# A change to a kernel

A Trainium2 kernel in Tile for eight cores. Each change is traced through the code before it is run; then its result is given, and at the end why.

## The inputs

From the reference program:

~~~python
D_MODEL = 1024
BATCH = 1
SEQ = 1024
DEPTH = 1
DILATED_PATTERNS = ((128, 1), (512, 4), (2048, 16))
N_GROUPS = len(DILATED_PATTERNS)
HEADS_PER_GROUP = 4
N_HEADS_A = N_GROUPS * HEADS_PER_GROUP
HEAD_DIM = 128
QKV_WIDTH = N_HEADS_A * HEAD_DIM
ATTN_OUT = HEADS_PER_GROUP * HEAD_DIM
CONV_DIM = D_MODEL
CONV_WIDTH = 31
D_FF = 2816
FFN_CONV_WIDTH = 3
N_BUCKETS = 32
MAX_DISTANCE = 2048
IN_WIDTH = 3 * QKV_WIDTH + 2 * CONV_DIM + 2 * D_MODEL
RMS_EPS = 1e-6
LN_EPS = 1e-5
NEG_INF = -1e30
kernel_name = "hybrid_dilated_attn_conformer_convffn"
_drawn_inputs = setup_float32
def setup_float32(seed: int = 0) -> dict:
    key = jax.random.key(0)
    ks = jax.random.split(key, 24)
    f32 = jnp.float32
    nrm = lambda k, shape, scale: jax.random.normal(k, shape, f32) * scale
    gain = lambda k, shape: 1.0 + 0.05 * jax.random.normal(k, shape, f32)
    return {
        "x": jax.random.normal(ks[0], (BATCH, SEQ, D_MODEL), f32),
        "w_in": nrm(ks[1], (DEPTH, D_MODEL, IN_WIDTH), D_MODEL ** -0.5),
        "b_gate": nrm(ks[2], (DEPTH, 2 * D_MODEL), 0.02),
        "rel_bias": nrm(ks[3], (N_BUCKETS, N_HEADS_A), 0.5),
        "w_attn_out": nrm(ks[4], (DEPTH, ATTN_OUT, D_MODEL), ATTN_OUT ** -0.5),
        "conv_dw_w": nrm(ks[5], (DEPTH, CONV_WIDTH, CONV_DIM), CONV_WIDTH ** -0.5),
        "conv_dw_b": nrm(ks[6], (DEPTH, CONV_DIM), 0.02),
        "conv_ln_g": gain(ks[7], (DEPTH, CONV_DIM)),
        "conv_ln_b": nrm(ks[8], (DEPTH, CONV_DIM), 0.02),
        "conv_pw_w": nrm(ks[9], (DEPTH, CONV_DIM, D_MODEL), CONV_DIM ** -0.5),
        "w_out": nrm(ks[10], (DEPTH, D_MODEL, D_MODEL), D_MODEL ** -0.5),
        "norm_mix_pre": gain(ks[11], (DEPTH, D_MODEL)),
        "norm_mix_post": gain(ks[12], (DEPTH, D_MODEL)),
        "norm_ffn_pre": gain(ks[13], (DEPTH, D_MODEL)),
        "norm_ffn_post": gain(ks[14], (DEPTH, D_MODEL)),
        "w_up": nrm(ks[15], (DEPTH, D_MODEL, 2 * D_FF), D_MODEL ** -0.5),
        "ffn_conv_w": nrm(ks[16], (DEPTH, FFN_CONV_WIDTH, 2 * D_FF), FFN_CONV_WIDTH ** -0.5),
        "ffn_conv_b": nrm(ks[17], (DEPTH, 2 * D_FF), 0.02),
        "w_down": nrm(ks[18], (DEPTH, D_FF, D_MODEL), D_FF ** -0.5),
    }
def setup_float32(seed=0):
    import zlib
    import numpy as np
    out = dict(_drawn_inputs(seed))
    spreads = {}
    factors = {'b_gate': 8.0, 'conv_ln_b': 3.492, 'ffn_conv_b': 3.476}
    for name, (base, spread) in spreads.items():
        noise = np.random.default_rng([zlib.crc32(name.encode()), seed]).standard_normal(out[name].shape)
        drawn = base * np.exp(spread * noise) if base else spread * noise
        out[name] = __import__('jax').numpy.asarray(drawn.astype(out[name].dtype))
    for name, factor in factors.items():
        out[name] = (out[name] * factor).astype(out[name].dtype)
    return out
def setup_inputs():
    return {k: jnp.asarray(v).astype(jnp.bfloat16) for k, v in setup_float32(0).items()}
~~~

## The kernel

This version passes the check below.

~~~python
from contextlib import ExitStack
import math
import numpy as np
import ml_dtypes
import concourse.bass as bass
import concourse.tile as tile
import concourse.replica_groups as rgs
from concourse import mybir
BF = mybir.dt.bfloat16
F32 = mybir.dt.float32
ACT = mybir.ActivationFunctionType
ALU = mybir.AluOpType
AX = mybir.AxisListType
GROUPS = [list(range(8))]
P = 128
K8 = 8
TK = 130
ARMS = 512
NPE = 13
NDV = 13
NPO = 5
NE = 5
TAGS = {
    "wglu": "xs_b", "crecv": "an", "ohs": "w_ao", "bc": "w_pw0", "tg": "sendC", "xo_h": "cs", "xo_tok": "t1", "g_post": "cs",
    "x1": "recv_c", "mixed": "hoT", "x1t": "sq", "fin": "tz", "h2": "zc", "h2n": "hoT", "nmu2": "rv", "var": "rv",
    "wd0": "w_g0", "wd1": "w_g1", "wd2": "w_g2", "wd3": "w_g3", "wd4": "w_pw0", "wd5": "w_pw1",
    "fu": "th", "accP": "th", "every0": "w_ao", "every1": "w_o0", "ft": "accD", "dg": "pT1", "R": "pe1", "hN": "xs_a", "jk0": "pe0", "jk1": "pe1",
    "wu0": "wu0", "wu1": "hT", "wu2": "xs_b", "wu3": "wk", "wu4": "wv", "wu5": "xs_a", "wu6": "wq", "wu7": "diag",
    "wu8": "wu0", "wu9": "hT", "wu10": "xs_b",
    "ac0": "qT", "ac1": "kT", "ac2": "kv0", "ad0": "vt", "ad1": "pT0", "ad2": "pT1", "ge0": "B", "ge1": "cn", "ge2": "sendC",
}
BUFS = {"sq": 2, "rv": 2}
XN = ("pe0", "pe1", "pT0", "pT1")
XW = 640
def input_shard_spec():
    return {}
def _bucket(d):
    me = 16
    df = np.maximum(d, 1).astype(np.float32)
    large = me + (np.log(df / np.float32(me)) / np.float32(math.log(2048 / me)) * np.float32(16)).astype(np.int32)
    large = np.minimum(large, 31)
    return np.where(d < me, d, large)
def _onehot():
    tab = np.zeros((33, 5 * XW), np.float32)
    for t in range(5):
        for y in range(XW):
            dl = 511 - y
            if t == 0:
                d, r = 2 * dl, 1
            elif t == 1:
                d, r = 2 * dl - 1, 1
            elif t == 2:
                d, r = 2 * dl + 1, 1
            elif t == 3:
                d, r = 2 * dl, 4
            else:
                d, r = 2 * dl, 16
            ok = d >= 0 and d % r == 0 and d // r <= 128
            tab[int(_bucket(np.array([d]))[0]) if ok else 32, t * XW + y] = 1.0
    return tab.astype(ml_dtypes.bfloat16)
def kernel(tc, ins, outs):
    nc = tc.nc
    V, S, T, G, Q = nc.vector, nc.scalar, nc.tensor, nc.gpsimd, nc.sync
    st = ExitStack()
    pid = nc.partition_id()
    par = pid % 2
    oth = (pid + 1) % 2
    slot = pid // 2
    x = ins["x"]
    w_in = ins["w_in"][0]
    out = outs[0][0]
    ident_c = nc.inline_tensor(np.eye(128).astype(ml_dtypes.bfloat16), name="ident_c")
    rev_c = nc.inline_tensor(np.eye(128)[::-1].astype(ml_dtypes.bfloat16), name="rev_c")
    oh_c = nc.inline_tensor(_onehot(), name="oh_c")
    hm = np.ones((8, 128), np.float32)
    hm[0] = 0.0
    hm_c = nc.inline_tensor(hm, name="hm_c")
    dram = st.enter_context(tc.tile_pool(name="dr", bufs=1, space=bass.MemoryType.DRAM))
    sb = st.enter_context(tc.tile_pool(name="sb", bufs=1))
    def mk(shape, dt, name, tag=None, bufs=1):
        return sb.tile(list(shape), dt, name=name, tag=TAGS.get(name, tag or name), bufs=BUFS.get(TAGS[name], 1) if name in TAGS else bufs)
    hT = mk([P, K8, 512], BF, name="hT")
    wq3 = [mk([P, K8, 3, P], BF, name="w" + c) for c in "qkv"]
    diag = mk([P, NPE, P], BF, name="diag")
    cn = mk([P, 30 + 1024], BF, name="cn")
    B = mk([P, 1408], BF, name="B")
    ident = mk([P, P], BF, name="ident")
    rev = mk([P, P], BF, name="rev")
    vecA = mk([P, 8], F32, name="vecA")
    vecB = mk([P, 32], F32, name="vecB")
    ones = mk([P, P], BF, name="ones")
    vecT = mk([P, 232], F32, name="vecT")
    xoT = mk([P, K8, TK], BF, name="xoT")
    hoT = mk([P, K8, TK], BF, name="hoT")
    recv_c = mk([P, K8, TK], BF, name="recv_c")
    recv_a = mk([P, K8, 65], BF, name="recv_a")
    hmask = mk([P, 1], F32, name="hmask")
    V.memset(ones[:], 1.0 / 1024)
    I32 = mybir.dt.int32
    MAGIC = float(0x5F3759DF)
    HS = math.sqrt(0.375)
    def rsqrt(out, v, n, name):
        y = mk([P, n], F32, name="qy" + name, tag="qy" + str(n), bufs=2)
        a = mk([P, n], F32, name="qa" + name, tag="qa" + str(n), bufs=2)
        V.tensor_scalar(out=y[:].bitcast(I32), in0=v.bitcast(I32), scalar1=-0.5, scalar2=MAGIC, op0=ALU.mult, op1=ALU.add)
        V.scalar_tensor_tensor(out=a[:], in0=y[:], scalar=HS, in1=y[:], op0=ALU.mult, op1=ALU.mult)
        V.tensor_tensor(out=a[:], in0=a[:], in1=v, op=ALU.mult)
        V.scalar_tensor_tensor(out=a[:], in0=a[:], scalar=-HS * 10.0 / 3.0, in1=a[:], op0=ALU.add, op1=ALU.mult)
        V.scalar_tensor_tensor(out=out, in0=a[:], scalar=1.875, in1=y[:], op0=ALU.add, op1=ALU.mult)
    st.enter_context(tc.manual_schedule(engines={mybir.EngineType.PE, mybir.EngineType.Activation, mybir.EngineType.DVE, mybir.EngineType.SP}))
    def rows(ap):
        return ap.rearrange("(r c) -> r c", c=P)
    xr = x[0].rearrange("(l two) d -> two l d", two=2)
    xs = mk([P, 4, 1024], BF, name="xs_a")
    wglu = mk([P, K8, 2, 2 * P], BF, name="wglu")
    wv = w_in[:, 0:4608].rearrange("(k p) (s j c) -> j p k s c", p=P, s=9, j=4)
    wg = w_in[:, 4608:6656].rearrange("(k p) (s j c) -> j p k s c", p=P, s=2, j=4)
    vec0 = mk([8, P], BF, name="vec0")
    vec1 = mk([32, P], BF, name="vec1")
    vec2 = mk([128, P], BF, name="vec2")
    vec3 = mk([96, P], BF, name="vec3")
    rbj = mk([33, 3], BF, name="rbj")
    xo_tok = mk([P, 1024], BF, name="xo_tok")
    xo_h = mk([2, 1024], BF, name="xo_h")
    ohs = mk([33, 4 * XW], BF, name="ohs")
    bc = mk([1, 4 * XW], BF, name="bc")
    big = []
    def ld(out, in_, depth=4):
        n = int(np.prod(out.shape[1:]))
        if n >= 2048:
            h = out.shape[1] // 2
            ld(out[:, 0:h, :], in_[:, 0:h, :], depth)
            ld(out[:, h:2 * h, :], in_[:, h:2 * h, :], depth)
            return
        d = Q.dma_start(out=out, in_=in_)
        if len(big) >= depth:
            tc.add_manual_dep(d.ins, big[-depth].ins.name, mybir.DependencyInfo(mybir.DependencyClass.Sync, mybir.DependencyReason.DATA), reason="bound the load backlog")
        big.append(d)
    S.dma_start(out=ident[:], in_=ident_c[:])
    S.dma_start(out=vec0[:], in_=rows(ins["norm_mix_pre"][0]))
    for n in range(4):
        ld(out=xs[:, n, :], in_=xr[bass.ds(par, 1), n * P:(n + 1) * P, :].rearrange("o l d -> (o l) d"))
    for h in range(4):
        for s in (1, 0):
            ld(out=wglu[:, 2 * h:2 * h + 2, s, :], in_=wg[bass.ds(slot, 1), :, 2 * h:2 * h + 2, s, :].rearrange("o p k c -> (o p) k c"), depth=5)
    glu_last = big[-1]
    for s in (6, 7, 8, 3, 0, 4, 1, 5, 2):
        ld(out=wq3[s // 3][:, :, s % 3, :], in_=wv[bass.ds(slot, 1), :, :, s, :].rearrange("o p k c -> (o p) k c"))
    V.memset(rbj[:], -1e30)
    G.dma_start(out=rbj[0:32, :], in_=ins["rel_bias"].rearrange("b (g j) -> j b g", j=4)[bass.ds(slot, 1), :, :].rearrange("o b g -> (o b) g"), allow_slow_non_contiguous=True)
    gl = G.dma_start(out=rev[:], in_=rev_c[:])
    tc.add_manual_dep(gl.ins, glu_last.ins.name, mybir.DependencyInfo(mybir.DependencyClass.Sync, mybir.DependencyReason.DATA), reason="the GLU weights go first")
    G.dma_start(out=ohs[:, 0:XW], in_=oh_c[:, 0:XW])
    G.dma_start(out=ohs[:, XW:2 * XW], in_=oh_c[:, :].rearrange("b (t y) -> t b y", t=5)[bass.ds(par + 1, 1), :, :].rearrange("o b y -> (o b) y"))
    G.dma_start(out=ohs[:, 2 * XW:4 * XW], in_=oh_c[:, 3 * XW:5 * XW])
    G.dma_start(out=vec1[1:32, :], in_=ins["conv_dw_w"][0].rearrange("t (j c) -> j t c", c=P)[bass.ds(pid, 1), :, :].rearrange("o t c -> (o t) c"))
    G.dma_start(out=vec1[0:1, :], in_=rows(ins["conv_dw_b"][0])[bass.ds(pid, 1), :])
    wz = mk([P, 512], BF, name="wz")
    V.memset(wz[:], 0.0)
    def warm(n, pw_):
        for _ in range(n):
            T.matmul(pw_[:], lhsT=wz[:, 0:P], rhs=wz[:], start=True, stop=True)
    ps_cm = tc.tile_pool(name="ps", bufs=1, space=bass.MemoryType.PSUM)
    ps = ps_cm.__enter__()
    def mm_ps(shape=(P, 512), dt=F32):
        return ps.tile(list(shape), dt, name="mm", tag="mm", bufs=3)
    def tr_ps(shape):
        return ps.tile(list(shape), BF, name="tr", tag="tr", bufs=1)
    tv = mm_ps([P, 8], BF)
    T.transpose(tv[:], vec0[:], ident[0:8, 0:8])
    V.tensor_copy(out=vecA[:], in_=tv[:])
    gpre = vecA[:, 0:8]
    lng = vecT[:, 0:8]
    lnb = vecT[:, 8:16]
    gpost = vecT[:, 16:24]
    bgate = vecT[:, 24:40]
    gffn = vecT[:, 40:48]
    fcw = vecT[:, 48:180]
    fcb = vecT[:, 180:224]
    dww = vecB[:, 1:32]
    dwb = mk([P, 1], F32, name="dwb")
    def vec1_cm():
        tv1 = mm_ps([P, 32], BF)
        T.transpose(tv1[:], vec1[:], ident[0:32, 0:32])
        V.tensor_scalar(out=vecB[:], in0=tv1[:], scalar1=0.5, scalar2=None, op0=ALU.mult)
        V.tensor_copy(out=dwb[:], in_=tv1[:, 0:1])
        for t0, t1_ in ((0, 6), (6, NPE)):
            G.tensor_tensor(out=diag[:, t0:t1_, :], in0=ident[:].unsqueeze(1).to_broadcast([P, t1_ - t0, P]),
                            in1=dww[:, t0:t1_].unsqueeze(2).to_broadcast([P, t1_ - t0, P]), op=ALU.mult)
    scr = dram.tile([1, 4 * XW], BF, name="scr")
    cuts = sorted(set(range(0, 4 * XW, 512)) | set(range(0, 4 * XW, XW)) | {4 * XW})
    bps = {}
    def bias_mm(h):
        bps[h] = ps.tile([P, 1536], F32, name="bps", tag="sp", bufs=1)
        for a, b in zip(cuts, cuts[1:]):
            if (a >= 1536) == (h == 1):
                g = (0, 0, 1, 2)[a // XW]
                T.matmul(bps[h][0:1, a - 1536 * h:b - 1536 * h], lhsT=rbj[:, g:g + 1], rhs=ohs[:, a:b], start=True, stop=True, skip_group_check=True)
    def bias_ev(h):
        a, b = ((0, 1536), (1536, 4 * XW))[h]
        S.copy(out=bc[0:1, a:b], in_=bps[h][0:1, 0:b - a])
    def bias_st():
        S.dma_start(out=scr[:], in_=bc[:])
    def bias_ld():
        for (c, t, tt) in ((0, 0, 1), (256, 1, 1), (512, 2, 2), (896, 3, 3)):
            n = 128 * (tt + 1)
            off = t * XW + 511 - 128 * tt - 127
            a0 = scr[0, off:off + n]
            Q.dma_start(out=B[:, c:c + n], in_=bass.AP(a0.tensor, a0.offset, [[1, P], [1, n]]))
    G.dma_start(out=xo_tok[:], in_=x[0][bass.ds(pid * 128, 128), :])
    G.dma_start(out=xo_h[:], in_=x[0][bass.ds(((pid + 7) % 8) * 128 + 126, 2), :])
    V.memset(vec2[:], 0.0)
    G.dma_start(out=vec2[0:8, :], in_=rows(ins["conv_ln_g"][0]))
    G.dma_start(out=vec2[8:16, :], in_=rows(ins["conv_ln_b"][0]))
    G.dma_start(out=vec2[16:24, :], in_=rows(ins["norm_mix_post"][0]))
    G.dma_start(out=vec2[24:40, :], in_=rows(ins["b_gate"][0]))
    G.dma_start(out=vec2[40:48, :], in_=rows(ins["norm_ffn_pre"][0]))
    fw = ins["ffn_conv_w"][0].flatten().rearrange("(r c) -> r c", c=P)
    G.dma_start(out=vec2[48:128, :], in_=fw[0:80, :])
    G.dma_start(out=vec3[0:52, :], in_=fw[80:132, :])
    G.dma_start(out=vec3[52:96, :], in_=rows(ins["ffn_conv_b"][0]))
    G.dma_start(out=hmask[:], in_=hm_c[:].rearrange("r (p o) -> r p o", o=1)[bass.ds(pid, 1), :, :].rearrange("r p o -> (r p) o"), allow_slow_non_contiguous=True)
    epsT = mk([P, 1], F32, name="epsT")
    V.memset(epsT[:], 1e-6)
    ssx = mk([P, 4], F32, name="ssx")
    rsx = mk([P, 4], F32, name="rsx")
    def sumsq(n, e):
        junk = mk([P, 1024], BF, name="junk", tag=XN[n % 4])
        if e is V:
            V.tensor_tensor_reduce(out=junk[:], in0=xs[:, n, :], in1=xs[:, n, :], op0=ALU.mult, op1=ALU.add, scale=1.0 / 1024, scalar=0.0, accum_out=ssx[:, n:n + 1])
        else:
            S.activation(out=junk[:], in_=xs[:, n, :], func=ACT.Square, scale=1.0 / 32, accum_out=ssx[:, n:n + 1])
    def rstd4():
        S.activation(out=rsx[:], in_=ssx[:], func=ACT.Abs_reciprocal_sqrt, bias=epsT[:])
    PG = {}
    c2 = mk([P, 2, 512], BF, name="c2")
    crecv = mk([P, 512], BF, name="crecv")
    kvr = mk([P, 2, 512], BF, name="kvr")
    cn2 = cn[:, 30:30 + 1024].rearrange("p (l two) -> p two l", two=2)
    tgs = {}
    def glu_ev1(b):
        pv, pg = PG[b]
        tg = tgs[b] = mk([P, 512], BF, name="tg", tag="tg", bufs=2)
        V.tensor_tensor(out=pg[:], in0=pg[:], in1=R[:], op=ALU.mult)
        S.activation(out=tg[:], in_=pg[:], func=ACT.Tanh, scale=0.5)
    def glu_ev2(b):
        pv, pg = PG[b]
        V.scalar_tensor_tensor(out=c2[:, b, :], in0=tgs[b][:], scalar=1.0, in1=pv[:], op0=ALU.add, op1=ALU.mult)
        V.tensor_tensor(out=c2[:, b, :], in0=c2[:, b, :], in1=R[:], op=ALU.mult)
    cc_cm = tc.collective(replica_groups=GROUPS, shared_outs=[crecv[:], kvr[:], recv_c[:], recv_a[:]], sems=4)
    cc = cc_cm.__enter__()
    def pair_send(i, dst, src_of):
        for arm in tc.SwitchCoreId([mybir.EngineType.Pool], n=ARMS):
            rank = arm.logical % 8
            phys = rgs.logical_to_physical_core_id(arm.logical - rank + (rank ^ 1), arm.node_id_4)
            mask = rgs.get_dma_mask_from_physical(arm.pa.phys, phys)
            assert bin(mask).count("1") == 16
            to = rgs.CoreAddress.from_physical(phys)
            cc.remote_dma(dst, src_of(rank % 2), remote_sem=cc.sems[i], pid=to.pnc, routing_id=to.rid, dma_engine_mask=mask)
        cc.wait_inc(cc.sems[i], 16, acquire=[dst])
    def a2a(i, dst, src):
        inc = cc.remote_dma_broadcast_einops(dst, src, remote_sem=cc.sems[i], rearrange="R p S f -> S p R f")
        cc.wait_inc(cc.sems[i], inc, acquire=[dst])
    qT = mk([P, 3, 512], BF, name="qT")
    kT = mk([P, 2, 512], BF, name="kT")
    kv0 = mk([P, 2, 512], BF, name="kv0")
    vt = mk([P, 2, 4, P], BF, name="vt")
    def kproj(g):
        pk = mm_ps()
        for k in range(8):
            T.matmul(pk[:], lhsT=wq3[1][:, k, g, :], rhs=hN[:, k, :], start=(k == 0), stop=(k == 7))
        S.copy(out=kv0[:, 0, :] if g == 0 else kT[:, g - 1, :], in_=pk[:])
    def qproj(g):
        pq = mm_ps()
        for k in range(8):
            T.matmul(pq[:], lhsT=wq3[0][:, k, g, :], rhs=hN[:, k, :], start=(k == 0), stop=(k == 7))
        S.mul(out=qT[:, g, :], in_=pq[:], mul=float(128 ** -0.5))
    def vproj(n):
        pvv = mm_ps()
        for k in range(8):
            T.matmul(pvv[:, 0:384], lhsT=hT[:, k, n * P:(n + 1) * P], rhs=wq3[2][:, k, :, :], start=(k == 0), stop=(k == 7))
        S.activation(out=kv0[:, 1, n * P:(n + 1) * P], in_=pvv[:, 0:128], func=ACT.Copy, scale=rsx[:, n:n + 1])
        S.activation(out=vt[:, :, n, :], in_=pvv[:, 128:384].rearrange("p (g c) -> p g c", g=2), func=ACT.Copy, scale=rsx[:, n:n + 1])
    V.memset(cn[:, 0:30], 0.0)
    pre = mk([P, 1], F32, name="pre")
    S.activation(out=pre[:], in_=epsT[:], func=ACT.Abs_reciprocal_sqrt)
    sumsq(0, S)
    sumsq(1, V)
    sumsq(2, S)
    tpa = ps.tile([P, 6, 512], BF, name="tpa", tag="sp", bufs=1)
    tpb = mm_ps([P, 2, 512], BF)
    tk = [tpb[:, k, :] for k in range(2)] + [tpa[:, k, :] for k in range(6)]
    for n in range(4):
        for k in range(8):
            T.transpose(tk[k][:, n * P:(n + 1) * P], xs[:, n, k * P:(k + 1) * P], ident[:])
    sumsq(3, S)
    rstd4()
    for k in (2, 5):
        S.activation(out=hT[:, k, :], in_=tk[k], func=ACT.Copy, scale=gpre[:, k:k + 1])
    def hev(k):
        V.tensor_scalar(out=hT[:, k, :], in0=tk[k], scalar1=gpre[:, k:k + 1], scalar2=None, op0=ALU.mult)
    for k in (0, 1, 3, 4):
        hev(k)
    dg = mk([P, 4, P], BF, name="dg")
    for n in range(4):
        V.tensor_scalar(out=dg[:, n, :], in0=ident[:], scalar1=rsx[:, n:n + 1], scalar2=1024.0, op0=ALU.mult, op1=ALU.mult)
    for k in (6, 7):
        hev(k)
    R = mk([P, 512], BF, name="R")
    pg0 = ps.tile([P, 512], F32, name="pg", tag="tr", bufs=1)
    pv0 = ps.tile([P, 512], F32, name="pv", tag="po", bufs=1)
    pg1 = mm_ps()
    pv1 = mm_ps()
    PG[0], PG[1] = (pv0, pg0), (pv1, pg1)
    def glu_mm(pp, k, s, b):
        T.matmul(pp[:], lhsT=wglu[:, k, s, b * P:(b + 1) * P], rhs=hT[:, k, :], start=(k == 0), stop=(k == 7))
    for k in range(8):
        glu_mm(pg0, k, 1, 0)
        glu_mm(pv0, k, 0, 0)
        glu_mm(pg1, k, 1, 1)
        if k == 5:
            pR = mm_ps()
            T.matmul(pR[:], lhsT=ones[:], rhs=dg[:].rearrange("p n c -> p (n c)"), start=True, stop=True)
            S.copy(out=R[:], in_=pR[:])
    for k in range(8):
        glu_mm(pv1, k, 0, 1)
    hN = mk([P, K8, 512], BF, name="hN")
    wup = ins["w_up"][0].rearrange("(k p) (s c) -> p k s c", p=P, s=2)
    wdn = ins["w_down"][0].rearrange("(k p) c -> p k c", p=P)
    WU, WD = {}, {}
    def load_up(j, b0, nb):
        w = mk([P, K8, 2, nb * P], BF, name="wu%d" % j)
        for s in range(2):
            for h in range(nb // 2):
                ld(out=w[:, :, s, h * 256:(h + 1) * 256], in_=wup[:, :, s, b0 * P + h * 256:b0 * P + (h + 1) * 256])
        for b in range(nb):
            WU[b0 + b] = (w, b * P)
    def load_down(j):
        nb = min(4, 22 - 4 * j)
        w = mk([P, nb, 1024], BF, name="wd%d" % j)
        for h in range(0, nb, 2):
            ld(out=w[:, h:h + 2, :], in_=wdn[:, 4 * j + h:4 * j + h + 2, :])
        for b in range(nb):
            WD[4 * j + b] = w[:, b, :]
    def tiles(n):
        tl = []
        lo = max(0, n - 1)
        for kk in range(lo, n + 1):
            tl.append((0, 0, kk, 0 + kk - (n - 1), 0))
        for kk in range(lo, n + 1):
            tl.append((0, 1, kk, 2 + kk - (n - 1), 3))
        for kk in range(max(0, n - 2), n + 1):
            tl.append((1, 2, kk, 4 + kk - (n - 2), 1))
        for kk in range(0, n + 1):
            tl.append((2, 3, kk, 7 + kk - (n - 3), 2))
        return tl
    KK = {0: kv0[:, 0, :], 1: kvr[:, 0, :], 2: kT[:, 0, :], 3: kT[:, 1, :]}
    VV = {0: lambda t: kv0[:, 1, t * P:(t + 1) * P], 3: lambda t: kvr[:, 1, t * P:(t + 1) * P],
          1: lambda t: vt[:, 0, t, :], 2: lambda t: vt[:, 1, t, :]}
    SP, PEX, RL, PT, NT = {}, {}, {}, {}, {}
    def scores(n):
        tl = tiles(n)
        sp = ps.tile([P, 1536], F32, name="sp", tag="sp", bufs=1)
        def runs(key):
            r = []
            for i, e in enumerate(tl):
                if r and i % 4 != 0 and key(tl[i - 1], e):
                    r[-1][1] += 1
                else:
                    r.append([i, 1])
            return r
        for i, c in runs(lambda a, b: b[3] == a[3] + 1):
            T.matmul(sp[:, i * P:(i + c) * P], lhsT=rev[:], rhs=B[:, tl[i][3] * P:(tl[i][3] + c) * P],
                     start=(i % 4 == 0), stop=False, skip_group_check=True)
        for i, c in runs(lambda a, b: b[1] == a[1] and b[2] == a[2] + 1):
            g, kr, kk = tl[i][0], tl[i][1], tl[i][2]
            T.matmul(sp[:, i * P:(i + c) * P], lhsT=qT[:, g, n * P:(n + 1) * P], rhs=KK[kr][:, kk * P:(kk + c) * P],
                     start=False, stop=True, skip_group_check=True)
        W = len(tl) * P
        nm = mk([P, 1], F32, name="nm", tag="nm", bufs=2)
        SP[n], NT[n] = sp, nm
        V.tensor_reduce(out=nm[:], in_=sp[:, 0:W], axis=AX.X, op=ALU.max, negate=True)
    def sexp(n):
        sp, nm, W = SP[n], NT[n], len(tiles(n)) * P
        pe = mk([P, 1408], BF, name="pe", tag="pe%d" % (n % 2))
        l = mk([P, 1], F32, name="l", tag="l", bufs=2)
        S.activation(out=pe[:, 0:W], in_=sp[:, 0:W], func=ACT.Exp, bias=nm[:], scale=1.0, accum_out=l[:])
        PEX[n], RL[n] = pe, l
    def pscale(n):
        W = len(tiles(n)) * P
        rl = mk([P, 1], F32, name="rl", tag="rl", bufs=2)
        V.reciprocal(out=rl[:], in_=RL[n][:])
        V.tensor_scalar(out=PEX[n][:, 0:W], in0=PEX[n][:, 0:W], scalar1=rl[:], scalar2=None, op0=ALU.mult)
    def ptr(n):
        nt = len(tiles(n))
        pT = mk([P, 11, P], BF, name="pT", tag="pT%d" % (n % 2))
        PT[n] = pT
        h = (nt + 1) // 2
        for c0, c1, w in ((0, h, 0), (h, nt, 1)):
            tp = tr_ps([P, K8, P]) if w == 0 else mm_ps([P, K8, P], BF)
            for i in range(c0, c1):
                T.transpose(tp[:, i - c0, :], PEX[n][:, i * P:(i + 1) * P], ident[:])
            if w == 0 or n != 1:
                S.copy(out=pT[:, c0:c1, :], in_=tp[:, 0:c1 - c0, :])
            else:
                V.tensor_copy(out=pT[:, c0:c1, :], in_=tp[:, 0:c1 - c0, :])
    def pvm(n):
        tl = tiles(n)
        nt = len(tl)
        po = ps.tile([P, P], F32, name="po", tag="po", bufs=1)
        for i, e in enumerate(tl):
            T.matmul(po[:], lhsT=VV[e[4]](e[2]), rhs=PT[n][:, i, :], start=(i == 0), stop=(i == nt - 1))
        (S.copy if n >= 2 else V.tensor_copy)(out=sendA[:, 2 * n:2 * n + 2, 1:65], in_=po[:].rearrange("p (r i) -> p r i", r=2))
    def conv(h):
        pc = mm_ps()
        for t in range(NPE):
            T.matmul(pc[:], lhsT=diag[:, t, :], rhs=cn[:, h * 512 + t:h * 512 + t + 512], start=(t == 0), stop=(t == NPE - 1))
        return pc
    def conv_ev(h, pc):
        V.scalar_tensor_tensor(out=sendC[:, 4 * h:4 * h + 4, 2:TK], in0=pc[:].rearrange("p (r i) -> p r i", r=4), scalar=dwb[:],
                               in1=accD[:, h * 512:(h + 1) * 512].rearrange("p (r i) -> p r i", r=4), op0=ALU.add, op1=ALU.add)
    def taps(a, b):
        for t in range(a, b):
            src = cn[:, t:t + 1024]
            if t == NPE:
                V.tensor_scalar(out=accD[:], in0=src, scalar1=dww[:, t:t + 1], scalar2=None, op0=ALU.mult)
            else:
                V.scalar_tensor_tensor(out=accD[:], in0=src, scalar=dww[:, t:t + 1], in1=accD[:], op0=ALU.mult, op1=ALU.add)
    def par_view(ap, q):
        return ap.rearrange("p (m two) -> p two m", two=2)[:, bass.ds(q, 1), :].rearrange("p o m -> p (o m)")
    def half_taps(a, b, mine):
        for t in range(a, b):
            q = par if mine == (t % 2 == 0) else oth
            o, src = par_view(accD[:], q), par_view(cn[:, t:t + 1024], q)
            if mine and t <= NPE + 1:
                V.tensor_scalar(out=o, in0=src, scalar1=dww[:, t:t + 1], scalar2=None, op0=ALU.mult)
            else:
                V.scalar_tensor_tensor(out=o, in0=src, scalar=dww[:, t:t + 1], in1=o, op0=ALU.mult, op1=ALU.add)
    ptn = [NPE + NDV]
    def ptap():
        t = ptn[0]
        ptn[0] += 1
        for h in range(2):
            hs = slice(h * 512, h * 512 + 512)
            src = cn[:, t + h * 512:t + h * 512 + 512]
            if t == NPE + NDV:
                S.activation(out=accP[:, hs], in_=src, func=ACT.Copy, scale=dww[:, t:t + 1])
            else:
                tp_ = mk([P, 512], F32, name="tp_", tag=("zc", "tz", "cs", "t1")[2 * (t % 2) + h])
                S.activation(out=tp_[:], in_=src, func=ACT.Copy, scale=dww[:, t:t + 1])
                G.tensor_tensor(out=accP[:, hs], in0=accP[:, hs], in1=tp_[:], op=ALU.add)
    def rstd_cm(pq, eps, name):
        v = mk([P, TK], F32, name="rv" + name, tag="rv", bufs=2)
        V.tensor_scalar(out=v[:], in0=pq, scalar1=eps, scalar2=None, op0=ALU.add)
        r = mk([P, TK], BF, name="rr" + name, tag="rr", bufs=2)
        rsqrt(r[:], v[:], TK, name)
        return r
    def rstd_act(pq, name):
        r = mk([P, TK], BF, name="rr" + name, tag="rr", bufs=2)
        S.activation(out=r[:], in_=pq, func=ACT.Abs_reciprocal_sqrt, bias=epsT[:])
        return r
    def bcast(r):
        return r[:].unsqueeze(1).to_broadcast([P, K8, TK])
    def ownprep1():
        tpo = tr_ps([P, K8, P])
        for k in range(8):
            T.transpose(tpo[:, k, :], xo_tok[:, k * P:(k + 1) * P], ident[:])
        S.copy(out=xoT[:, :, 2:TK], in_=tpo[:])
        tph = mm_ps([P, K8, P], BF)
        for k in range(8):
            T.transpose(tph[:, k, 0:2], xo_h[:, k * P:(k + 1) * P], ident[0:2, 0:2])
        S.activation(out=xoT[:, :, 0:2], in_=tph[:, :, 0:2], func=ACT.Copy, scale=hmask[:])
        sq = mk([P, K8, TK], BF, name="sq", tag="sq", bufs=2)
        S.activation(out=sq[:], in_=xoT[:], func=ACT.Square)
        return sq
    def ownprep1b():
        for k in range(8):
            S.activation(out=hoT[:, k, :], in_=xoT[:, k, :], func=ACT.Copy, scale=gpre[:, k:k + 1])
    def ownprep2(sq):
        pq = mm_ps()
        for k in range(8):
            T.matmul(pq[:, 0:TK], lhsT=ones[:], rhs=sq[:, k, :], start=(k == 0), stop=(k == 7))
        r0 = rstd_cm(pq[:, 0:TK], 1e-6, "0")
        V.tensor_tensor(out=hoT[:], in0=hoT[:], in1=bcast(r0), op=ALU.mult)
    def gate(o0, o1):
        for o in range(o0, o1):
            pg = mm_ps()
            for k in range(8):
                T.matmul(pg[:, 0:TK], lhsT=w_g[o // 4][:, k, (o % 4) * P:(o % 4 + 1) * P], rhs=hoT[:, k, :], start=(k == 0), stop=(k == 7))
            S.activation(out=th[:, o, :], in_=pg[:, 0:TK], func=ACT.Tanh, bias=bgate[:, o:o + 1], scale=0.5)
    def ln1():
        sqc = mk([P, K8, TK], BF, name="sqc", tag="sq", bufs=2)
        S.activation(out=sqc[:], in_=recv_c[:], func=ACT.Square)
        return sqc
    def ln1b(sqc):
        pm = mm_ps()
        for k in range(8):
            T.matmul(pm[:, 0:TK], lhsT=ones[:], rhs=recv_c[:, k, :], start=(k == 0), stop=(k == 7))
        pq2 = mm_ps()
        for k in range(8):
            T.matmul(pq2[:, 0:TK], lhsT=ones[:], rhs=sqc[:, k, :], start=(k == 0), stop=(k == 7))
        S.copy(out=mub[:], in_=pm[:, 0:TK])
        V.tensor_copy(out=mu[:], in_=pm[:, 0:TK])
        nmu2 = mk([P, TK], F32, name="nmu2")
        V.scalar_tensor_tensor(out=nmu2[:], in0=mu[:], scalar=-1.0, in1=mu[:], op0=ALU.mult, op1=ALU.mult)
        var = mk([P, TK], F32, name="var")
        V.scalar_tensor_tensor(out=var[:], in0=pq2[:, 0:TK], scalar=1e-5, in1=nmu2[:], op0=ALU.add, op1=ALU.add)
        lnv.append(var)
    lnv = []
    def lnr1():
        V.tensor_tensor(out=zc[:], in0=recv_c[:], in1=bcast(mub), op=ALU.subtract)
    def lnr2():
        rsqrt(rc[:], lnv[0][:], TK, "c")
    def ln2():
        for hs in (slice(0, 4), slice(4, 8)):
            V.tensor_tensor(out=zc[:, hs, :], in0=zc[:, hs, :], in1=rc[:].unsqueeze(1).to_broadcast([P, 4, TK]), op=ALU.mult)
        for k in (6, 7):
            S.activation(out=zc[:, k, :], in_=zc[:, k, :], func=ACT.Identity, scale=lng[:, k:k + 1], bias=lnb[:, k:k + 1])
        for h in range(2):
            for k in range(4 * h, 4 * h + 4 - 2 * h):
                V.tensor_scalar(out=zc[:, k, :], in0=zc[:, k, :], scalar1=lng[:, k:k + 1], scalar2=lnb[:, k:k + 1], op0=ALU.mult, op1=ALU.add)
            S.activation(out=tz[:, 4 * h:4 * h + 4, :], in_=zc[:, 4 * h:4 * h + 4, :], func=ACT.Tanh)
    def ln3(h):
        hs = slice(4 * h, 4 * h + 4)
        V.scalar_tensor_tensor(out=cs[:, hs, :], in0=tz[:, hs, :], scalar=1.0, in1=zc[:, hs, :], op0=ALU.add, op1=ALU.mult)
    def an_cp():
        V.tensor_copy(out=an[:].rearrange("p s (i two) -> p s two i", two=2), in_=recv_a[:].rearrange("p (s two) i -> p s two i", two=2))
    def pw():
        for b0 in (0, 3, 6):
            b1 = min(8, b0 + 3)
            py = mm_ps((P, 3, TK))
            for h in range(2):
                for o in range(b0, b1):
                    for k in range(4 * h, 4 * h + 4):
                        T.matmul(py[:, o - b0, :], lhsT=w_pw[k // 4][:, k % 4, o * P:(o + 1) * P], rhs=cs[:, k, :],
                                 start=(k == 0 and o == b0), stop=(k == 7), skip_group_check=True)
            if b0 == 3:
                an_cp()
            V.scalar_tensor_tensor(out=t1[:, b0:b1, :], in0=th[:, 8 + b0:8 + b1, :], scalar=1.0, in1=py[:, 0:b1 - b0, :], op0=ALU.add, op1=ALU.mult)
    glu_ev1(0)
    glu_ev1(1)
    glu_ev2(0)
    glu_ev2(1)
    pair_send(0, crecv[:], lambda p: c2[:, 1 - p, :])
    sendA = mk([P, 8, 65], BF, name="sendA")
    sendC = mk([P, 8, TK], BF, name="sendC")
    V.memset(sendA[:, 0, 0:1], 0.0)
    V.memset(sendC[:, 0, 0:2], 0.0)
    S.copy(out=cn2[:, bass.ds(par, 1), :].rearrange("p o l -> p (o l)"), in_=c2[:, bass.ds(par, 1), :].rearrange("p o l -> p (o l)"))
    bias_mm(0)
    bias_ev(0)
    vec1_cm()
    vproj(0)
    for k in range(8):
        V.tensor_tensor(out=hN[:, k, :], in0=hT[:, k, :], in1=R[:], op=ALU.mult)
    accD = mk([P, 1024], F32, name="accD")
    half_taps(NPE, NPE + NE, True)
    vproj(1)
    bias_mm(1)
    bias_ev(1)
    bias_st()
    vproj(2)
    S.copy(out=cn2[:, bass.ds(oth, 1), :].rearrange("p o l -> p (o l)"), in_=crecv[:])
    vproj(3)
    kproj(0)
    w_g = [mk([P, K8, 512], BF, name="w_g%d" % i) for i in range(4)]
    w_pw = [mk([P, 4, 1024], BF, name="w_pw%d" % i) for i in range(2)]
    w_ao = mk([P, 4, 1024], BF, name="w_ao")
    w_o = [mk([P, 4, 1024], BF, name="w_o%d" % i) for i in range(2)]
    wgt = w_in[:, 6656:8704].rearrange("(k p) c -> p k c", p=P)
    for i in range(4):
        for h in range(2):
            ld(out=w_g[i][:, 4 * h:4 * h + 4, :], in_=wgt[:, 4 * h:4 * h + 4, i * 512:(i + 1) * 512])
        if i == 0:
            bias_ld()
    for i in range(2):
        for h in range(2):
            ld(out=w_pw[i][:, 2 * h:2 * h + 2, :], in_=ins["conv_pw_w"][0].rearrange("(k p) c -> p k c", p=P)[:, 4 * i + 2 * h:4 * i + 2 * h + 2, :])
    for h in range(2):
        ld(out=w_ao[:, 2 * h:2 * h + 2, :], in_=ins["w_attn_out"][0].rearrange("(k p) c -> p k c", p=P)[:, 2 * h:2 * h + 2, :])
    for i in range(2):
        for h in range(2):
            ld(out=w_o[i][:, 2 * h:2 * h + 2, :], in_=ins["w_out"][0].rearrange("(k p) c -> p k c", p=P)[:, 4 * i + 2 * h:4 * i + 2 * h + 2, :])
    for j in range(3):
        load_up(j, 2 * j, 2)
    half_taps(NPE, NPE + NE, False)
    taps(NPE + NE, NPE + 6)
    pair_send(1, kvr[:], lambda p: kv0[:])
    accP = mk([P, 1024], F32, name="accP")
    ptap()
    qproj(0)
    ptap()
    sq0 = ownprep1()
    mu = mk([P, TK], F32, name="mu")
    mub = mk([P, TK], BF, name="mub")
    rc = mk([P, TK], BF, name="rc")
    kproj(1)
    ptap()
    taps(NPE + 6, NPE + 8)
    tvc = tr_ps([P, 224])
    T.transpose(tvc[:, 0:128], vec2[:], ident[:])
    T.transpose(tvc[:, 128:224], vec3[:], ident[0:96, 0:96])
    V.tensor_copy(out=vecT[:, 0:224], in_=tvc[:])
    gffb = mk([P, 8], BF, name="gffb")
    V.tensor_copy(out=gffb[:], in_=tvc[:, 40:48])
    V.tensor_scalar(out=vecT[:, 0:40], in0=vecT[:, 0:40], scalar1=0.5, scalar2=None, op0=ALU.mult)
    qproj(1)
    ownprep1b()
    ownprep2(sq0)
    kproj(2)
    ptap()
    qproj(2)
    ptap()
    for j in (3, 4):
        load_up(j, 2 * j, 2)
    taps(NPE + 8, NPE + 10)
    scores(0)
    sexp(0)
    pc0 = conv(0)
    taps(NPE + 10, NPE + 12)
    scores(1)
    sexp(1)
    pscale(0)
    taps(NPE + 12, NPE + NDV)
    V.tensor_tensor(out=accD[:], in0=accD[:], in1=accP[:], op=ALU.add)
    th = mk([P, 16, TK], BF, name="th")
    cs = mk([P, K8, TK], BF, name="cs")
    t1 = mk([P, K8, TK], BF, name="t1")
    zc = mk([P, K8, TK], BF, name="zc", tag="zc", bufs=1)
    tz = mk([P, K8, TK], BF, name="tz", tag="tz", bufs=1)
    conv_ev(0, pc0)
    pc1 = conv(1)
    ptr(0)
    conv_ev(1, pc1)
    V.tensor_copy(out=sendC[:, 1:8, 0:2], in_=sendC[:, 0:7, 128:130])
    a2a(2, recv_c[:], sendC[:])
    pscale(1)
    pvm(0)
    gate(0, 2)
    scores(2)
    ptr(1)
    gate(2, 4)
    sexp(2)
    pvm(1)
    gate(4, 6)
    load_down(0)
    sqc = ln1()
    pscale(2)
    scores(3)
    ln1b(sqc)
    ptr(2)
    gate(6, 7)
    sexp(3)
    pvm(2)
    lnr1()
    pscale(3)
    lnr2()
    gate(7, 9)
    ptr(3)
    load_down(1)
    load_up(5, 10, 2)
    gate(9, 11)
    pvm(3)
    S.copy(out=sendA[:, 1:8, 0:1], in_=sendA[:, 0:7, 64:65])
    a2a(3, recv_a[:], sendA[:])
    cc_cm.__exit__(None, None, None)
    ln2()
    gate(11, 14)
    ln3(0)
    ln3(1)
    gate(14, 16)
    S.activation(out=pre[:], in_=epsT[:], func=ACT.Abs_reciprocal_sqrt)
    load_down(2)
    load_up(6, 12, 2)
    load_up(7, 14, 2)
    load_down(3)
    an = mk([P, 4, TK], BF, name="an")
    pw()
    g_post = mk([P, 1024], BF, name="g_post")
    Q.dma_start(out=g_post[:], in_=ins["norm_ffn_post"][0:1, :].to_broadcast([P, 1024]))
    mixed = mk([P, K8, TK], BF, name="mixed")
    t2 = mk([P, K8, TK], BF, name="t2", tag="tz", bufs=1)
    for b0 in (0, 3, 6):
        b1 = min(8, b0 + 3)
        py = mm_ps((P, 3, TK))
        for o in range(b0, b1):
            for k in range(4):
                T.matmul(py[:, o - b0, :], lhsT=w_ao[:, k, o * P:(o + 1) * P], rhs=an[:, k, :], start=(k == 0), stop=(k == 3))
        V.scalar_tensor_tensor(out=t2[:, b0:b1, :], in0=th[:, b0:b1, :], scalar=1.0, in1=py[:, 0:b1 - b0, :], op0=ALU.add, op1=ALU.mult)
        V.tensor_tensor(out=mixed[:, b0:b1, :], in0=t1[:, b0:b1, :], in1=t2[:, b0:b1, :], op=ALU.add)
    ones4 = mk([P, P], BF, name="ones4")
    V.memset(ones4[:], 0.25 / 1024)
    wm = ps.tile([P, 512], F32, name="warm", tag="tr", bufs=1)
    pr = ps.tile([P, 512], F32, name="pr", tag="po", bufs=1)
    po2 = [mm_ps() for b in range(3)]
    sqo = mk([P, K8, TK], BF, name="sqo", tag="sq", bufs=2)
    for b in range(3):
        b0, b1 = 3 * b, min(8, 3 * b + 3)
        for ks in (range(6), range(6, 8)):
            for o in range(b0, b1):
                for k in ks:
                    T.matmul(po2[b][:, (o - b0) * TK:(o - b0 + 1) * TK], lhsT=w_o[k // 4][:, k % 4, o * P:(o + 1) * P], rhs=mixed[:, k, :],
                             start=(k == 0 and o == b0), stop=(k == 7), skip_group_check=True)
        S.activation(out=sqo[:, b0:b1, :], in_=po2[b][:, 0:(b1 - b0) * TK].rearrange("p (o t) -> p o t", t=TK), func=ACT.Square)
        for o in range(b0, b1):
            V.tensor_scalar(out=t1[:, o, :], in0=po2[b][:, (o - b0) * TK:(o - b0 + 1) * TK], scalar1=gpost[:, o:o + 1], scalar2=None, op0=ALU.mult)
        V.tensor_scalar(out=t1[:, b0:b1, 0:2], in0=t1[:, b0:b1, 0:2], scalar1=hmask[:], scalar2=None, op0=ALU.mult)
    for k in range(8):
        T.matmul(pr[:, 0:TK], lhsT=ones4[:], rhs=sqo[:, k, :], start=(k == 0), stop=(k == 7))
    warm(9, wm)
    r1 = rstd_act(pr[:, 0:TK], "1")
    x1 = mk([P, K8, TK], BF, name="x1")
    sq2 = mk([P, K8, TK], BF, name="sq2", tag="sq", bufs=2)
    h2 = mk([P, K8, TK], BF, name="h2", tag="zc", bufs=1)
    HS2 = (slice(0, 4), slice(4, 8))
    rb = r1[:].unsqueeze(1).to_broadcast([P, 4, TK])
    for hs in HS2:
        V.tensor_tensor(out=t1[:, hs, :], in0=t1[:, hs, :], in1=rb, op=ALU.mult)
    for hs in HS2:
        V.tensor_tensor(out=x1[:, hs, :], in0=t1[:, hs, :], in1=xoT[:, hs, :], op=ALU.add)
        S.activation(out=sq2[:, hs, :], in_=x1[:, hs, :], func=ACT.Square)
    for hs in HS2:
        V.tensor_tensor(out=h2[:, hs, :], in0=x1[:, hs, :], in1=gffb[:, hs].unsqueeze(2).to_broadcast([P, 4, TK]), op=ALU.mult)
    RAW = 2
    h2n = mk([P, K8, TK], BF, name="h2n")
    every = [mk([P, 4, 1024], BF, name="every%d" % i) for i in range(2)]
    x1t = mk([P, 1024], BF, name="x1t")
    ps_cm.__exit__(None, None, None)
    ps2 = st.enter_context(tc.tile_pool(name="ps2", bufs=1, space=bass.MemoryType.PSUM))
    py = [ps2.tile([P, 512], F32, name="py%d" % c, tag="big%d" % c, bufs=1) for c in range(2)]
    FA = {}
    R2 = {}
    PU = {}
    def up_mm(i):
        w, co = WU[i]
        if i < 20:
            pu = ps2.tile([P, 2, TK], F32, name="pu", tag="pu", bufs=5)
            PU[i] = [pu[:, 0, :], pu[:, 1, :], pu]
        else:
            PU[i] = [ps2.tile([P, 2, TK], F32, name="pu", tag="pu", bufs=5)[:, 0, :] for s in range(2)]
        for s in range(2):
            for k in range(8):
                T.matmul(PU[i][s], lhsT=w[:, k, s, co:co + P], rhs=(h2 if i < RAW else h2n)[:, k, :], start=(k == 0), stop=(k == 7))
    def up_r2(i):
        V.tensor_tensor(out=PU[i][2][:], in0=PU[i][2][:], in1=R2[0][:].unsqueeze(1).to_broadcast([P, 2, TK]), op=ALU.mult)
    def up_ac(i):
        ac = [mk([P, P], F32, name="a%s%d" % ("cd"[s], i % 3)) for s in range(2)]
        FA[i] = ac
        for s in range(2):
            ch = s * 22 + i
            S.activation(out=ac[s][:], in_=PU[i][s][:, 2:TK], func=ACT.Identity, bias=fcb[:, ch:ch + 1], scale=fcw[:, 88 + ch:89 + ch])
        for s, t in ((0, 1), (1, 1), (0, 0), (1, 0)) if i < 20 else ((0, 1), (0, 0), (1, 1), (1, 0)):
            ch = s * 22 + i
            V.scalar_tensor_tensor(out=ac[s][:], in0=PU[i][s][:, t:t + P], scalar=fcw[:, t * 44 + ch:t * 44 + ch + 1], in1=ac[s][:], op0=ALU.mult, op1=ALU.add)
    def up_blk(i):
        up_mm(i)
        up_ac(i)
    def act_blk(i):
        ac = FA[i]
        ge = mk([P, P], F32, name="ge%d" % (i % 3))
        S.activation(out=ge[:], in_=ac[0][:], func=ACT.Gelu_apprx_tanh)
        f = mk([P, P], BF, name="f", tag="f", bufs=5)
        (G if i < 21 else V).tensor_tensor(out=f[:], in0=ge[:], in1=ac[1][:], op=ALU.mult)
        FA[i] = f
    def down_blk(i):
        for c in range(2):
            T.matmul(py[c][:], lhsT=FA[i][:], rhs=WD[i][:, c * 512:(c + 1) * 512], start=(i == 0), stop=(i == 21))
    LAG = 4
    up_mm(0)
    pr2 = ps2.tile([P, 512], F32, name="pr2", tag="st", bufs=1)
    for k in range(8):
        T.matmul(pr2[:, 0:TK], lhsT=ones[:], rhs=sq2[:, k, :], start=(k == 0), stop=(k == 7))
    R2[0] = rstd_act(pr2[:, 0:TK], "2")
    up_mm(1)
    V.tensor_tensor(out=h2n[:], in0=h2[:], in1=bcast(R2[0]), op=ALU.mult)
    up_r2(0)
    up_r2(1)
    up_ac(0)
    S.activation(out=pre[:], in_=epsT[:], func=ACT.Gelu_apprx_tanh)
    up_ac(1)
    for i in range(22):
        if i >= RAW:
            up_blk(i)
        if i == 6:
            tpx = ps2.tile([P, K8, P], BF, name="tpx", tag="st", bufs=1)
            for k in range(8):
                T.transpose(tpx[:, k, :], x1[:, k, 2:TK], ident[:])
            S.copy(out=x1t[:], in_=tpx[:].rearrange("p k c -> p (k c)"))
        if i >= 1:
            act_blk(i - 1)
        if i >= LAG:
            down_blk(i - LAG)
        if i in (1, 3, 5):
            load_up(8 + i // 2, 16 + (i // 2) * 2, 2)
            if i < 5:
                load_down(4 + i // 2)
    act_blk(21)
    S.activation(out=pre[:], in_=epsT[:], func=ACT.Abs_reciprocal_sqrt)
    sst = mk([P, 1], F32, name="sst")
    ssy = mk([P, 2], F32, name="ssy")
    ft = mk([P, 2, 512], F32, name="ft")
    for i0, i1 in ((22 - LAG, 21), (21, 22)):
        for c in range(2):
            for i in range(i0, i1):
                T.matmul(py[c][:], lhsT=FA[i][:], rhs=WD[i][:, c * 512:(c + 1) * 512], start=False, stop=(i == 21))
    for c in range(2):
        jk = mk([P, 512], BF, name="jk%d" % c)
        S.activation(out=jk[:], in_=py[c][:], func=ACT.Square, scale=1.0 / 32, accum_out=ssy[:, c:c + 1])
        V.tensor_tensor(out=ft[:, c, :], in0=py[c][:], in1=g_post[:, c * 512:(c + 1) * 512], op=ALU.mult)
        if c == 0:
            V.tensor_scalar(out=sst[:], in0=ssy[:, 0:1], scalar1=1e-6, scalar2=None, op0=ALU.add)
    ry = mk([P, 1], F32, name="ry")
    S.activation(out=ry[:], in_=ssy[:, 1:2], func=ACT.Abs_reciprocal_sqrt, bias=sst[:])
    fin = mk([P, 1024], BF, name="fin")
    fu = mk([P, 512], BF, name="fu")
    S.activation(out=fu[:], in_=ft[:, 1, :], func=ACT.Copy, scale=ry[:])
    V.scalar_tensor_tensor(out=fin[:, 0:512], in0=ft[:, 0, :], scalar=ry[:], in1=x1t[:, 0:512], op0=ALU.mult, op1=ALU.add)
    V.tensor_tensor(out=fin[:, 512:1024], in0=fu[:], in1=x1t[:, 512:1024], op=ALU.add)
    POOL, SPE = mybir.EngineType.Pool, mybir.EngineType.SP
    orow = out.rearrange("(r p) f -> p r f", p=P)
    with tc.collective(replica_groups=GROUPS, shared_outs=[every[0][:], every[1][:]], sems=7) as cc:
        for arm in tc.SwitchCoreId([POOL, SPE], n=ARMS):
            node = arm.node_id_4
            rank = arm.logical % 8
            base = arm.logical - rank
            phys = [rgs.logical_to_physical_core_id(base + r, node) for r in range(8)]
            mask = [rgs.get_dma_mask_from_physical(phys[r], phys[0]) for r in range(8)]
            if rank != 0:
                to = rgs.CoreAddress.from_physical(phys[0])
                cc.remote_dma(every[rank // 4][:, rank % 4, :], fin[:], remote_sem=cc.sems[rank - 1], pid=to.pnc, routing_id=to.rid, dma_engine_mask=mask[rank])
            else:
                cc.wait_entry_barrier(synchronizes=[every[0][:], every[1][:]])
                Q.dma_start(out=orow[:, 0, :], in_=fin[:])
                for r in (1, 2, 4, 5, 6, 3, 7):
                    e = every[r // 4][:, r % 4, :]
                    cc.wait_inc(cc.sems[r - 1], bin(mask[r]).count("1"), acquire=[e])
                    Q.dma_start(out=orow[:, r, :], in_=e)
    st.close()
~~~

## The check

Each version is built for the chip and then run in the instruction-level simulator with its race detector on. The run must end, and the outputs must be finite and agree with the reference within bounds. A version can fail by a data race, a semaphore race, a deadlock, NaN or inf, wrong values, a read of memory that it has not written, or a refusal by the build. The simulator fills memory that was never written with NaN and refuses most reads of bytes that still belong to an earlier tile. Tile gives a tile its slot at its first write; tiles of one tag take their slots in the order in which the code first writes them, while other ready work may be reordered; a deadlock over slots is found when the kernel is built. The race detector takes semaphore waits and drains, with what follows from them, as order. Queue order serves between TensorE's matmuls and transposes, except in the row-tile case below; on another engine it does not order a compute instruction's write after an earlier compute instruction's read, whatever the distance. It also counts as data races, when nothing orders them, two engines on one PSUM bank and 32-partition quadrant, reads included; two matmuls from different row tiles of one tiling mode into one bank and quadrant; and two Pool instructions in which different Q7 cores both read or both write the same 16 partitions, the cores being counted from each operand's start partition. A wait on an engine's compute instruction covers its earlier compute instructions. Most reads of SBUF or PSUM bytes last written under another tensor's name are refused, padding included.

## Change 1, to the kernel above

~~~diff
--- before.py
+++ after.py
@@ -481,6 +481,8 @@
         for k in range(8):
             T.matmul(pq[:, 0:TK], lhsT=ones[:], rhs=sq[:, k, :], start=(k == 0), stop=(k == 7))
         r0 = rstd_cm(pq[:, 0:TK], 1e-6, "0")
+        return r0
+    def ownprep3(r0):
         V.tensor_tensor(out=hoT[:], in0=hoT[:], in1=bcast(r0), op=ALU.mult)
     def gate(o0, o1):
         for o in range(o0, o1):
@@ -605,23 +607,24 @@
     V.tensor_copy(out=gffb[:], in_=tvc[:, 40:48])
     V.tensor_scalar(out=vecT[:, 0:40], in0=vecT[:, 0:40], scalar1=0.5, scalar2=None, op0=ALU.mult)
     qproj(1)
-    ownprep1b()
-    ownprep2(sq0)
+    taps(NPE + 8, NPE + 9)
+    r0 = ownprep2(sq0)
+    taps(NPE + 9, NPE + 10)
+    ownprep3(r0)
     kproj(2)
     ptap()
     qproj(2)
     ptap()
     for j in (3, 4):
         load_up(j, 2 * j, 2)
-    taps(NPE + 8, NPE + 10)
+    taps(NPE + 10, NPE + 11)
     scores(0)
     sexp(0)
     pc0 = conv(0)
-    taps(NPE + 10, NPE + 12)
+    taps(NPE + 11, NPE + NDV)
     scores(1)
     sexp(1)
     pscale(0)
-    taps(NPE + 12, NPE + NDV)
     V.tensor_tensor(out=accD[:], in0=accD[:], in1=accP[:], op=ALU.add)
     th = mk([P, 16, TK], BF, name="th")
     cs = mk([P, K8, TK], BF, name="cs")
@@ -640,35 +643,35 @@
     scores(2)
     ptr(1)
     gate(2, 4)
+    sqc = ln1()
     sexp(2)
     pvm(1)
-    gate(4, 6)
     load_down(0)
-    sqc = ln1()
+    gate(4, 5)
+    ln1b(sqc)
+    gate(5, 6)
     pscale(2)
     scores(3)
-    ln1b(sqc)
     ptr(2)
-    gate(6, 7)
+    gate(6, 8)
+    lnr2()
+    lnr1()
     sexp(3)
     pvm(2)
-    lnr1()
     pscale(3)
-    lnr2()
-    gate(7, 9)
+    gate(8, 10)
     ptr(3)
+    ln2()
     load_down(1)
     load_up(5, 10, 2)
-    gate(9, 11)
+    gate(10, 13)
     pvm(3)
     S.copy(out=sendA[:, 1:8, 0:1], in_=sendA[:, 0:7, 64:65])
     a2a(3, recv_a[:], sendA[:])
     cc_cm.__exit__(None, None, None)
-    ln2()
-    gate(11, 14)
     ln3(0)
     ln3(1)
-    gate(14, 16)
+    gate(13, 16)
     S.activation(out=pre[:], in_=epsT[:], func=ACT.Abs_reciprocal_sqrt)
     load_down(2)
     load_up(6, 12, 2)
~~~

### Trace

1. The hunks in order.
 - Hunk 1 ends `ownprep2` at `return r0` and moves the in-place multiply on `hoT` to a new `ownprep3(r0)`. It touches tags `rr` and `hoT`.
 - Hunk 2, preparation: the calls `ownprep1b()` and `ownprep2(sq0)` go. In come `taps(NPE + 8, NPE + 9)`, `r0 = ownprep2(sq0)`, `taps(NPE + 9, NPE + 10)` and `ownprep3(r0)`.
 - Hunk 2, later taps: they are regrouped as 10 to 11 and 11 to `NDV`. The buffers are `accD`, `cn` and `dww`.
 - Hunk 3, gates: they are regrouped as 4-5, 5-6, 6-8, 8-10, 10-13 and 13-16.
 - Hunk 3, layer norm: `ln1`, `ln1b` and `ln2` move earlier, and `lnr2` comes before `lnr1`. The buffers include tags `sq`, `rv`, `mm`, `zc`, `tz`, with `rc`, `mu`, `mub` and `recv_c`.

2. The split of `ownprep2`. `r0 = rstd_cm(pq[:, 0:TK], 1e-6, "0")` writes a `[P, 130]` tile under tag `rr`, which has two buffers. Could it lose its slot before `ownprep3` reads it? The next `rr` tile is `rstd_act(..., "1")` after the output projection, so the slot stays. The added argument is the Python object itself, so the name is the same. Between writer and reader stands one tap on DVE, and Tile orders the read after the write with its semaphore. This closes.

3. `taps` coverage in hunk 2. Already done before the hunk: `half_taps(NPE, NPE + 5, ...)`, `taps(NPE + 5, NPE + 6)` and `taps(NPE + 6, NPE + 8)`. New calls cover offsets 8, 9, 10, then 11 and 12, since `NDV = 13`. Every offset from 0 to 12 appears once. The sum `accD + accP` still follows the last of them. `conv_ev` comes later still. The tap values are therefore complete.

4. The removed call. Question: who writes `hoT` before `ownprep3` reads it? The read is `V.tensor_tensor(out=hoT[:], in0=hoT[:], in1=bcast(r0), op=ALU.mult)`. The writer in the earlier version is `S.activation(out=hoT[:, k, :], in_=xoT[:, k, :], func=ACT.Copy, scale=gpre[:, k:k + 1])`, run for k = 0 to 7 inside `ownprep1b`.
 Other candidates are checked one by one. `ownprep1` writes `xoT[:, :, 2:TK]`, `xoT[:, :, 0:2]` and `sq`, and nothing in `hoT`. `ownprep2` writes a PSUM tile, `v`, `r` and the temporaries of `rsqrt`. The line `hoT = mk([P, K8, TK], BF, name="hoT")` only names the tile, and the memsets touch `ones`, `rbj`, `wz`, `vec2`, `epsT`, `cn`, `sendA` and `sendC`. `pair_send` delivers to `crecv` and `kvr`, and `a2a` to `recv_c` and `recv_a`. `mixed` and `h2n` share the tag but are different names, first written much later.

5. Is `ownprep1b()` called anywhere else after the change? Its definition remains in context between the two `ownprep` functions. Its only call stood between `qproj(1)` and `ownprep2(sq0)`. Hunk 2 deletes that line, and neither hunk 2 nor hunk 3 adds a call. Offsets in the hunk headers (+2 after the first, +3 after the second) leave no room for an added line elsewhere. So the call is gone.

6. What the machine then does. The first access to `hoT` is the DVE multiply, which both reads and writes all 8 x 130 columns on 128 partitions. Its output write gives the tile its slot, while its `in0` reads those same bytes before any value is in them. The tag `hoT` has no earlier tile, so the bytes are unwritten, or belong to nobody under that name. Data-wise, NaN times `r0` would be NaN, and `gate` would feed it as `rhs=hoT[:, k, :]` to every one of the 16 gate matmuls, then into `th`, `t1`, `t2` and the output. The read itself is the earlier event, and it happens on every core and on every schedule.

7. Early `ln1`. `sqc` takes tag `sq`, two buffers, with `sq0` the earlier user; `ones` matmuls have read `sq0` long before. ACT waits for `recv_c` on `cc.sems[2]`. The send of `sendC` stands before in program order and depends on `conv_ev(1, pc1)`, which needs nothing from after `ln1`. Could `sexp(2)` queued behind it deadlock? `sexp(2)` is needed by `pscale(2)` and `scores(3)` (tag `sp`), and neither feeds a peer's `sendC`. No cycle forms.

8. `ln1b` between `gate(4, 5)` and `gate(5, 6)`. It takes two of the three `mm` slots; `S.copy(out=mub...)`, the copy into `mu` and the `var` instruction release them. The readers sit on ACT behind `sexp(2)`, whose scores were issued earlier, and on DVE ahead of `pscale(2)`. The `rv` tag has two buffers: `rv0`, `nmu2`, `var`; `var` takes the slot of `rv0`, whose readers finished inside `rsqrt`. This closes.

9. `lnr2` before `lnr1`. `lnr2` reads `lnv[0]` and writes `rc`; `lnr1` reads `recv_c` and `mub` and writes `zc`. They share no output, and both precede `ln2`. `zc` shares its tag with `tp_`, whose last `ptap` readers stand before. `ln2` before `a2a(3, ...)` needs only `lng`, `lnb`, `zc` and `rc`. Gate pieces 0-2, 2-4, 4-5, 5-6, 6-8, 8-10, 10-13, 13-16 cover 16 blocks, all before `pw` and the use of `th`. Order holds.

10. Weighing. The regrouped taps, gates and layer norm close on their own lines. One fault remains, certain on every schedule: `hoT` is read by `ownprep3` with no earlier write, because the calls changed by hunk 2 drop `ownprep1b()`. NaN in the outputs would be the later consequence; the unwritten read comes first. The forecast is a failure by a read of memory that was never written.

Verdict before the run: it reads memory that it has not written, or goes out of bounds (chance of passing: 2 in 100).

### Result

The version read memory that it had not written, or went out of bounds.

~~~text
concourse.bass_interp.WorkerFailure: Worker process crashed during simulation: 1 (exit code 1), 2 (exit code 1), 3 (exit code 1), 4 (exit code 1), 7 (exit code 1)
Worker 1 raised RuntimeError: Attempt to read data for sbuf tensor hoT_120 (id: 20) accessed memory that's uninitialized
(The other workers' errors are in this exception's `raised`, and on stderr.)
~~~

## Trying a fix

Steps 4 to 6 found this fault: worker 1's refused tensor `hoT_120` is the `hoT` that `ownprep3` reads after the deleted `ownprep1b()`. The repair must supply that writer; its old place after `qproj(1)` follows `ownprep1`, which fills `xoT`. No other call was dropped.

~~~diff
--- before.py
+++ after.py
@@ -608,4 +608,5 @@
     V.tensor_scalar(out=vecT[:, 0:40], in0=vecT[:, 0:40], scalar1=0.5, scalar2=None, op0=ALU.mult)
     qproj(1)
+    ownprep1b()
     taps(NPE + 8, NPE + 9)
     r0 = ownprep2(sq0)
~~~

The eight ScalarE copies fill all 8 x 130 columns of `hoT`, and the multiply in `ownprep3` waits for them. They allocate no tile beyond `hoT` and no PSUM slot. The risk left is a fault that the first stop hid: the early `ln1` and `ln1b`, with two `mm` and two `rv` slots in use, or the early `ln2`. Their producers and slot releases all stand earlier in order, so a pass is likely. Chance of passing: 94 in 100.

The patched version passed the check.

The run confirms that the missing writer was the only fault the check saw; the patched version was not run on a chip. The patch cures the fault: `hoT` again holds the gained input before the multiply. It gives up nothing of the split, the regrouped taps or the layer-norm order. By the code, the call could also stand directly before `ownprep3(r0)` (not run). The run tested the hunks together, so none is proven alone.

## Why change 1 failed

The rule that decides the case is that an in-place operation reads its output operand, so an earlier instruction must have written those bytes. It comes from the check's statement and the message. Before the change the call order protected these lines, with the eight copies ahead of the multiply. A chip would be harmed too, by the code alone: `hoT` would hold leftover SBUF bytes times `r0`, and every `gate` matmul reads it (not run).

The trace in hindsight. Steps 4 to 6 decided it, and their finding holds. Two details are off. The list of memsets in step 4 leaves out `ones4`, which is written later and does not touch `hoT`. Step 6 counts 16 gate matmuls, but `gate` covers 16 output blocks with eight matmuls each, so 128 matmuls read `hoT`. Step 2 holds: `taps(NPE + 9, NPE + 10)` is the one tap between the writer and the reader of `r0`. Step 8 holds on the `rv` slots. The patched version keeps the same split of `ownprep2` and the same layer-norm and tap order, so its pass agrees, in the simulator, with steps 2, 3 and 7 to 9.

To carry over. When a change splits or reorders helper calls, check that whatever a removed call wrote is still written before anything reads it, and for each in-place operation such as `hoT` times `r0` name the instruction that first fills its input.
